# A change to a kernel

A Trainium2 kernel in raw Bass. Each change is traced through the code before it is run; then its result is given, and at the end why.

## The inputs

From the reference program:

~~~python
D_MODEL = 1024
BATCH = 1
SEQ = 1024
DEPTH = 1
D_MIX = D_MODEL
RWKV_HEADS = 8
RWKV_HEAD_DIM = 64
D_RWKV = RWKV_HEADS * RWKV_HEAD_DIM
DECAY_RANK = 64
ICLR_RANK = 64
GATE_RANK = 128
D_SHIFT = 3 * D_RWKV + DECAY_RANK + ICLR_RANK + GATE_RANK
S5_GROUP_CH = 16
D_S5 = D_MIX - D_RWKV
S5_GROUPS = D_S5 // S5_GROUP_CH
S5_STATE = 64
D_IN = D_SHIFT + D_S5
N_MEM = 256
XATTN_HEADS = 4
XATTN_HEAD_DIM = D_MODEL // XATTN_HEADS
N_EXPERT_GROUPS = 4
EXPERTS_PER_GROUP = 8
N_EXPERTS = N_EXPERT_GROUPS * EXPERTS_PER_GROUP
EXPERT_TOP_K = 2
D_EXPERT = 512
MOE_BLOCK = 128
RMS_EPS = 1e-6
GN_EPS = 64e-5
L2_EPS = 1e-12
kernel_name = "hybrid_rwkv7_s5_memxattn_hiermoe"
~~~

The reference program's inputs, by name, type and shape:

~~~text
x: float32 [1, 1024, 1024]
mem: float32 [1, 256, 1024]
norm_mix_w: float32 [1, 1024]
w_in: float32 [1, 1024, 2304]
mu_shift: float32 [1, 1792]
w0: float32 [1, 512]
w_decay_up: float32 [1, 64, 512]
a0: float32 [1, 512]
w_iclr_up: float32 [1, 64, 512]
w_gate_up: float32 [1, 128, 512]
k_k: float32 [1, 512]
k_a: float32 [1, 512]
r_k: float32 [1, 8, 64]
ln_x_w: float32 [1, 512]
ln_x_b: float32 [1, 512]
s5_lam_re: float32 [1, 32, 64]
s5_lam_im: float32 [1, 32, 64]
s5_log_dt: float32 [1, 32]
s5_b_re: float32 [1, 32, 64, 16]
s5_b_im: float32 [1, 32, 64, 16]
s5_c_re: float32 [1, 32, 16, 64]
s5_c_im: float32 [1, 32, 16, 64]
s5_d: float32 [1, 32, 16]
w_glu: float32 [1, 512, 512]
b_glu: float32 [1, 512]
w_mix_out: float32 [1, 1024, 1024]
norm_xattn_w: float32 [1, 1024]
norm_mem_w: float32 [1, 1024]
w_q: float32 [1, 1024, 1024]
w_k: float32 [1, 1024, 1024]
w_v: float32 [1, 1024, 1024]
w_o: float32 [1, 1024, 1024]
norm_moe_w: float32 [1, 1024]
w_router_group: float32 [1, 1024, 4]
b_router_group: float32 [1, 4]
w_router_expert: float32 [1, 4, 1024, 8]
b_router_expert: float32 [1, 4, 8]
w_exp_gate: float32 [1, 32, 1024, 512]
w_exp_up: float32 [1, 32, 1024, 512]
w_exp_down: float32 [1, 32, 512, 1024]
norm_final_w: float32 [1024]
~~~

## The kernel

This version passes the check below. Parts that the changes do not touch are left out, as marked.

~~~python
from contextlib import ExitStack
import concourse.bass as bass
import numpy as np
from concourse import mybir
F32 = mybir.dt.float32
I32 = mybir.dt.int32
U32 = mybir.dt.uint32
ALU = mybir.AluOpType
ACT = mybir.ActivationFunctionType
AX_X = mybir.AxisListType.X
ds = bass.ds
P = 128
D = 1024
T = 1024
KT = D // P
TT = T // P
HEADS, HD = 8, 64
J = HEADS * HD // P
CH = 64
NC = T // CH
N_SHIFT = 14
GROUPS, GC, NS = 32, 16, 64
PAIRS = GROUPS // 2
TAU = P // GC
SC = T // TAU
MEM = 256
XH = 4
NE, NG, EPG = 32, 4, 8
FE = 512
OVER = 2 * T // P - 1
SLOTS = (NE + OVER) * P
EPS = 1e-6
DECAY = float(np.exp(-0.5))
TWO_PI = 2.0 * np.pi
ROWS = {}
# ... lines 36 to 41 left out
NROWS = _at
def program(nc, I, out):
    ctx = ExitStack()
    with ctx:
        def sb(name, shape, dt=F32):
            return ctx.enter_context(nc.sbuf_tensor(name, shape, dt))
        sems = {}
        def sem(name):
            if name not in sems:
                sems[name] = ctx.enter_context(nc.semaphore(name))
            return sems[name]
        ONCE = {
# ... lines 54 to 59 left out
        def once(event):
            return next((name, events.index(event) + 1) for name, events in ONCE.items() if event in events)
        def reach(event):
            return sem(once(event)[0]), 1
        def reached(event):
            return sem(once(event)[0]), once(event)[1]
        arena = sb("arena", [P, 50 * 1024])
        def unit(a, n=1):
            return arena[:, a * 1024:(a + n) * 1024]
        ident = sb("ident", [P, P])
        ones = sb("ones", [P, P])
        blockones = sb("blockones", [P, P])
        pmask = sb("pmask", [P, P])
        strictU = sb("strictU", [P, P])
        lmask = sb("lmask", [P, 6, HD])
        lmask1T = sb("lmask1T", [P, HD])
        eye = sb("eye", [P, HD])
# ... lines 77 to 81 left out
        banks = [ctx.enter_context(nc.psum_tensor(f"bank{i}", [P, 512], F32)) for i in range(8)]
        def col(name, k=0):
            return pcol[:, ROWS[name][0] + k:ROWS[name][0] + k + 1]
        def cols(name):
            a, n = ROWS[name]
            return pcol[:, a:a + n]
        hT = unit(0, 8).rearrange("p (k t) -> p k t", k=KT)
        PT = unit(8, 14).rearrange("p (m t) -> p m t", m=N_SHIFT)
        uT = unit(22, 4).rearrange("p (j t) -> p j t", j=4)
        AR = unit(26, 8).rearrange("p (j c x) -> p j c x", j=J, c=NC)
        BK = unit(34, 8).rearrange("p (j c x) -> p j c x", j=J, c=NC)
        X = unit(26, 8).rearrange("p (i d) -> p i d", i=TT)
# ... lines 94 to 100 left out
        d_u = nc.dram_tensor("d_u", (4 * P, TAU, SC), F32).ap()
        d_z = nc.dram_tensor("d_z", (4 * P, TAU, SC), F32).ap()
        w_in = I["w_in"][0].rearrange("(k p) n -> p k n", p=P)
        sig, csum, gexp, ginv, gprev, kk, avec, tmp = (unit(42 + n) for n in range(8))
        gcol = sb("gcol", [P, NC, J])
# ... lines 106 to 108 left out
        Vt = unit(12, 4).rearrange("p (i c) -> p i c", i=TT)
        Gt = unit(1, 4).rearrange("p (i c) -> p i c", i=TT)
        rks = sb("rks", [P, TT, HEADS])
        Yt = unit(16, 4).rearrange("p (i c) -> p i c", i=TT)
        ARc = [unit(42 + s)[:, 0:512].rearrange("p (j x) -> p j x", j=J) for s in range(2)]
        BKz = [unit(44 + s).rearrange("p (h x) -> p h x", h=HEADS) for s in range(2)]
        UV = [unit(46)[:, 512 * s:512 * s + 512].rearrange("p (h v) -> p h v", h=HEADS) for s in range(2)]
        V0 = [unit(47)[:, 512 * s:512 * s + 512].rearrange("p (h v) -> p h v", h=HEADS) for s in range(2)]
        PM = unit(48).rearrange("p (h x) -> p h x", h=HEADS)
        BKT = unit(49)[:, 0:512].rearrange("p (j x) -> p j x", j=J)
        Zbd = unit(49)[:, 512:1024].rearrange("p (j x) -> p j x", j=J)
        LTbd = unit(5)[:, 0:512].rearrange("p (j x) -> p j x", j=J)
        TTbd = unit(5)[:, 512:1024].rearrange("p (j x) -> p j x", j=J)
        Xbd = unit(6)[:, 0:512].rearrange("p (j x) -> p j x", j=J)
        TS = unit(6)[:, 512:1024].rearrange("p (a j x) -> p a j x", a=2, j=J)
        Xst = unit(7)[:, 0:256].rearrange("p (j x) -> p j x", j=J)
        Qst = unit(7)[:, 256:512].rearrange("p (j x) -> p j x", j=J)
        Zst = unit(7)[:, 512:768].rearrange("p (j x) -> p j x", j=J)
        Ztmp = unit(7)[:, 768:1024].rearrange("p (j x) -> p j x", j=J)
# ... lines 128 to 140 left out
        KK = unit(12, 4)[0:16, :].rearrange("p (g x) -> p g x", g=GROUPS)
# ... lines 142 to 180 left out
        LG = unit(16)[:, 0:288].rearrange("p (i e) -> p i e", i=TT)
# ... lines 182 to 189 left out
        MS = unit(17)[:, 512:768].rearrange("p (i e) -> p i e", i=TT)
        MA = unit(17)[:, 768:1024].rearrange("p (i e) -> p i e", i=TT)
        RK = unit(46)[:, 0:256].rearrange("p (i e) -> p i e", i=TT)
        RT = unit(46)[:, 256:512].rearrange("p (i e) -> p i e", i=TT)
# ... lines 194 to 206 left out
        d_slot = nc.dram_tensor("d_slot", (SLOTS, 1), I32).ap()
        d_xn = nc.dram_tensor("d_xn", (T, D), F32).ap()
        d_y = nc.dram_tensor("d_y", (SLOTS, D), F32).ap()
        WG = [unit(a, 4).rearrange("p (k n) -> p k n", k=KT) for a in (26, 8)]
        WU = [unit(a, 4).rearrange("p (k n) -> p k n", k=KT) for a in (30, 12)]
        WD = [unit(a, 4).rearrange("p (k n) -> p k n", k=4) for a in (34, 38)]
# ... lines 213 to 224 left out
        def _(pool):
            n = [0]
            def step(ins):
                ins.then_inc(sem("pool_chain"), 1)
                n[0] += 1
                pool.wait_ge(sem("pool_chain"), n[0])
            def keep(view, op, base, pattern, cm, fill=0.0):
                step(pool.affine_select(out=view, in_=view, compare_op=op, fill=fill, base=base,
                                        pattern=pattern, channel_multiplier=cm))
# ... lines 234 to 267 left out
            for v in (unit(5), unit(6)[:, 0:512], unit(7)[:, 512:768], unit(44, 2), unit(47)[0:64, :], unit(49)[:, 512:1024]):
                step(pool.memset(v, 0.0))
            pool.sem_inc(*reach("bd_zero"))
            with pool.Fori(0, NC // 2) as cc:
                for s in range(2):
                    for lv in range(1, 6):
                        pool.wait_ge(sem("Xst_ready"), cc * 10 + (5 * s + lv))
                        pool.sem_inc(sem("pool_waits"), 1)
                        for p in range(2):
                            pool.tensor_copy(Xbd[64 * p:64 * p + 64, :, 64 * p:64 * p + 64],
                                             Xst[64 * p:64 * p + 64, :, :]).then_inc(sem("Xbd_ready"), 1)
            pool.wait_ge(sem("y_free"), 2 + NC)
# ... lines 280 to 297 left out
            def gather_block(s, n, ns, lead):
                idx_loaded, xb_loaded = (sem("idx_loaded0"), sem("xb_loaded0")) if s == 0 else (sem("idx_loaded1"), sem("xb_loaded1"))
                pool.wait_ge(sem("xT_ps"), n * 2 + 2 * lead)
                pool.dma_start(idx[s], d_slot[ds(n * P, P), :]).then_inc(idx_loaded, 16)
                pool.wait_ge(idx_loaded, ns * 16 + 16)
                pool.sem_inc(sem("pool_waits"), 1)
                pool.indirect_dma_start(xb[s], None, d_xn, bass.IndirectOffsetOnAxis(ap=idx[s], axis=0)).then_inc(xb_loaded, 16)
# ... lines 305 to 313 left out
            pool.sem_inc(sem("pool_waits"), 1)
# ... lines 315 to 322 left out
        def _(sp):
# ... lines 324 to 346 left out
            sp.dma_start(d_u.rearrange("(j p) a c -> p j (a c)", p=P), uT).then_inc(sem("u_stored"), 16)
            sp.wait_ge(*reached("bd_zero"))
            sp.wait_ge(sem("values_evac"), TT)
            with sp.Fori(0, NC // 2) as cc:
                for s in range(2):
                    staged = sem("staged0") if s == 0 else sem("staged1")
                    sp.wait_ge(sem("y_free"), cc * 2 + (s + 1))
                    c = cc * 2 + s
                    sp.dma_start(ARc[s], AR[:, :, ds(c, 1), :].rearrange("p j o x -> p j (o x)")).then_inc(staged, 16)
                    for p in range(2):
                        sp.dma_start(BKz[s][64 * p:64 * p + 64, p:HEADS:2, :],
                                     BK[64 * p:64 * p + 64, :, ds(c, 1), :].rearrange("p j o x -> p j (o x)")).then_inc(staged, 16)
                    for v in (UV, V0):
                        sp.dma_start(v[s][64:128, :, :], Vt[64 * s:64 * s + 64, ds(cc, 1), :].rearrange("p o (h v) -> p (o h) v", h=HEADS)
                                     ).then_inc(staged, 16)
            sp.wait_ge(sem("y_free"), 2 + NC)
            sp.wait_ge(sem("u_stored"), 16)
# ... lines 364 to 412 left out
            def load_expert(s, e, n, lead):
                g, u, d = (sem("wg0"), sem("wu0"), sem("wd0")) if s == 0 else (sem("wg1"), sem("wu1"), sem("wd1"))
                sp.wait_ge(sem("up_ps"), n + lead)
                sp.dma_start(WG[s], I["w_exp_gate"][0, ds(e, 1)].rearrange("o (p k) n -> p (o k) n", p=P)).then_inc(g, 16)
                sp.dma_start(WU[s], I["w_exp_up"][0, ds(e, 1)].rearrange("o (p k) n -> p (o k) n", p=P)).then_inc(u, 16)
                sp.wait_ge(sem("dn_ps"), n * 2 + 2 * lead)
                sp.dma_start(WD[s], I["w_exp_down"][0, ds(e, 1)].rearrange("o (p k) n -> p (o k) n", p=P)).then_inc(d, 16)
# ... lines 420 to 439 left out
        def norm_pe(pe, base, tiles):
            with pe.Fori(0, tiles // 2) as i:
                for s in range(2):
                    pe.wait_ge(sem("xs_ready"), i * 2 + (base + s + 1))
                    for q in range(2):
                        pe.wait_ge(sem("hT_ready"), i * 4 + (2 * base + 2 * s + q + 1))
                        for k in range(4):
                            t = pe.transpose(banks[4 + 2 * s + q][:, k * P:(k + 1) * P], xs[s][:, 4 * q + k, :], ident[:, :])
                        t.then_inc(sem("xsT_ps"), 1)
        @block.tensor
        def _(pe):
# ... lines 451 to 497 left out
            with pe.Fori(0, NC // 2) as cc:
                for s in range(2):
                    pe.wait_ge(sem("staged0") if s == 0 else sem("staged1"), cc * 80 + 80)
                    for h in range(HEADS):
                        m = pe.matmul(banks[h // 4][:, (h % 4) * P:(h % 4 + 1) * P], BKz[s][:, h, :], ARc[s][:, h // 2, :],
                                      start=True, stop=True)
                        if h % 4 == 3:
                            m.then_inc(sem("pm_ps"), 1)
                    for h in range(HEADS):
                        pe_out = banks[2][64 * (h % 2):64 * (h % 2) + 64, (h // 2) * 64:(h // 2) * 64 + 64]
                        m = pe.matmul(pe_out, ARc[s][:, h // 2, 0:64], BKz[s][:, h, 0:64], start=True, stop=True)
                    m.then_inc(sem("L_ps"), 1)
                    for j in range(J):
                        m = pe.matmul(banks[3][:, j * P:j * P + 64], BKz[s][:, 2 * j, :], ident[:, 0:64], start=True, stop=True)
                        m = pe.matmul(banks[3][:, j * P + 64:j * P + 128], BKz[s][:, 2 * j + 1, :], ident[:, 64:128], start=True, stop=True)
                    m.then_inc(sem("bkt_ps"), 1)
                    for lv in range(1, 6):
                        u = 5 * s + lv
                        pe.wait_ge(sem("TS_ready"), cc * 12 + (6 * s + lv))
                        for j in range(J):
                            m = pe.matmul(banks[4][:, j * 64:j * 64 + 64], LTbd[:, j, :], TS[:, 0, j, :], start=True, stop=True)
                        m.then_inc(sem("LxT_ps"), 1)
                        pe.wait_ge(sem("Xst_ready"), cc * 10 + u)
                        for j in range(J):
                            m = pe.matmul(banks[5][:, j * 64:j * 64 + 64], TTbd[:, j, :], Xst[:, j, :], start=True, stop=True)
                        pe.wait_ge(sem("Xbd_ready"), cc * 20 + 2 * u)
                        for j in range(J):
                            m = pe.matmul(banks[5][:, 256 + j * 64:256 + j * 64 + 64], Xbd[:, j, :], TS[:, 1, j, :], start=True, stop=True)
                        m.then_inc(sem("dT_ps"), 1)
                    pe.wait_ge(sem("Z_ready"), cc * 2 + (s + 1))
                    for h in range(HEADS):
                        o = banks[4][64 * (h % 2):64 * (h % 2) + 64, 256 + (h // 2) * 64:256 + (h // 2) * 64 + 64]
                        pe.matmul(o, ARc[s][:, h // 2, 0:64], Zbd[:, h // 2, 64 * (h % 2):64 * (h % 2) + 64], start=True, stop=False)
                        m = pe.matmul(o, PM[:, h, 0:64], V0[s][:, h, :], start=False, stop=True)
                    m.then_inc(sem("Q_ps"), 1)
                    pe.wait_ge(sem("y_free"), cc * 2 + (s + 1))
                    for j in range(J):
                        pe.matmul(banks[7][64 * s:64 * s + 64, j * P:(j + 1) * P], ARc[s][:, j, 64:128], Zbd[:, j, :],
                                  start=(j == 0), stop=False, skip_group_check=True)
                    pe.wait_ge(sem("TS_ready"), cc * 12 + (6 * s + 6))
                    pe.wait_ge(sem("Q_ready"), cc * 2 + (s + 1))
                    for j in range(J):
                        m = pe.matmul(banks[6][:, j * 64:j * 64 + 64], TTbd[:, j, :], Qst[:, j, :], start=True, stop=True)
                    m.then_inc(sem("U_ps"), 1)
                    pe.wait_ge(sem("U_ready"), cc * 4 + (2 * s + 2))
                    for h in range(HEADS):
                        o = banks[6][64 * (h % 2):64 * (h % 2) + 64, 256 + (h // 2) * 64:256 + (h // 2) * 64 + 64]
                        m = pe.matmul(o, BKT[:, h // 2, 64 * (h % 2):64 * (h % 2) + 64], UV[s][:, h, :], start=True, stop=True)
                    m.then_inc(sem("M_ps"), 1)
                    for h in range(HEADS):
                        m = pe.matmul(banks[7][64 * s:64 * s + 64, h * 64:h * 64 + 64], PM[:, h, 64:128], UV[s][:, h, :],
                                      start=False, stop=(h == HEADS - 1), skip_group_check=True)
                    m.then_inc(sem("y_ps"), 1)
            pe.wait_ge(*reached("ldrow_ready"))
# ... lines 552 to 663 left out
            def queries(t):
                for m in range(KT):
                    if m % 4 == 0:
                        pe.wait_ge(sem("qr_ready"), t * 2 + (m // 4 + 1))
                    for k in range(KT):
                        mm = pe.matmul(banks[m // 4][:, (m % 4) * P:(m % 4 + 1) * P], wq[:, k, m * P:(m + 1) * P], hB[:, k, ds(t * P, P)],
                                       start=(k == 0), stop=(k == KT - 1))
                    if m % 4 == 3:
                        mm.then_inc(sem("q_ps"), 1)
# ... lines 673 to 765 left out
        def norm_act(act, src, junk, base, tiles, use, stored=False, halves=None):
# ... lines 767 to 782 left out
        def _(act):
# ... lines 784 to 827 left out
            act.sem_inc(sem("y_free"), 2)
            with act.Fori(0, NC // 2) as cc:
                for s in range(2):
                    act.wait_ge(sem("PM_ready"), cc * 4 + (2 * s + 2))
                    act.wait_ge(*reached("bd_zero"))
                    for p in range(2):
                        a = act.activation(LTbd[64 * p:64 * p + 64, :, 64 * p:64 * p + 64],
                                           PM[0:64, :, 0:64].rearrange("s (j q) t -> s q j t", q=2)[:, p, :, :], ACT.Copy)
                        pass
                    for lv in range(6):
                        act.wait_ge(sem("TS_new"), cc * 12 + (6 * s + lv + 1))
                        for p in range(2):
                            a = act.activation(TTbd[64 * p:64 * p + 64, :, 64 * p:64 * p + 64], TS[64 * p:64 * p + 64, 1, :, :], ACT.Copy)
                        a.then_inc(sem("TS_ready"), 1)
                    act.wait_ge(sem("U_ps"), cc * 2 + (s + 1))
                    for p in range(2):
                        act.activation(UV[s][0:64, :, :].rearrange("s (j q) t -> s q j t", q=2)[:, p, :, :],
                                       banks[6][64 * p:64 * p + 64, 0:256].rearrange("s (j v) -> s j v", j=J), ACT.Copy).then_inc(sem("U_ready"), 1)
                    act.wait_ge(sem("y_ps"), cc * 2 + (s + 1))
                    act.activation(Yt[64 * s:64 * s + 64, ds(cc, 1), :].rearrange("p o c -> p (o c)"),
                                   banks[7][64 * s:64 * s + 64, :], ACT.Copy).then_inc(sem("Y_ready"), 1)
                    act.wait_ge(sem("Y_ready"), cc * 2 + (s + 1))
                    act.sem_inc(sem("y_free"), 1)
# ... lines 851 to 905 left out
            def queries_act(t, s):
                for h in range(2):
                    act.wait_ge(sem("q_ps"), t * 2 + (h + 1))
                    act.activation(qr[s][:, 4 * h:4 * h + 4, :].rearrange("p k t -> p (k t)"), banks[h][:, :], ACT.Copy).then_inc(sem("qr_ready"), 1)
# ... lines 910 to 984 left out
        def _(dve):
# ... lines 986 to 1047 left out
            dve.sem_inc(sem("Z_ready"), 1)
            heads = lambda m, n: m.rearrange("p (o x) -> p o x", o=1).to_broadcast((m.shape[0], n, m.shape[1]))
            with dve.Fori(0, NC // 2) as cc:
                for s in range(2):
                    dve.wait_ge(sem("y_free"), cc * 2 + (s + 2))
                    for q in range(2):
                        dve.wait_ge(sem("pm_ps"), cc * 4 + (2 * s + q + 1))
                        dve.tensor_tensor(PM[:, 4 * q:4 * q + 4, :], banks[q][:, :].rearrange("p (h x) -> p h x", h=4),
                                          heads(pmask[:, :], 4), ALU.mult).then_inc(sem("PM_ready"), 1)
                    dve.wait_ge(sem("L_ps"), cc * 2 + (s + 1))
                    dve.tensor_tensor(TS[:, 0, :, :], banks[2][:, 0:256].rearrange("p (j x) -> p j x", j=J), heads(lmask[:, 0, :], J), ALU.mult)
                    dve.wait_ge(sem("PM_ready"), cc * 4 + (2 * s + 2))
                    for p in range(2):
                        dve.tensor_tensor(TS[64 * p:64 * p + 64, 1, :, :], PM[0:64, p:HEADS:2, 0:64], heads(lmask1T[0:64, :], J), ALU.mult)
                    dve.drain()
                    dve.tensor_tensor(TS.rearrange("p a j x -> p (a j) x"), TS.rearrange("p a j x -> p (a j) x"), heads(eye[:, :], 2 * J), ALU.add).then_inc(sem("TS_new"), 1)
                    dve.wait_ge(sem("bkt_ps"), cc * 2 + (s + 1))
                    dve.tensor_copy(BKT.rearrange("p j x -> p (j x)"), banks[3][:, :])
                    for lv in range(1, 6):
                        dve.wait_ge(sem("LxT_ps"), cc * 10 + (5 * s + lv))
                        dve.tensor_tensor(Xst, banks[4][:, 0:256].rearrange("p (j x) -> p j x", j=J), heads(lmask[:, lv, :], J), ALU.mult).then_inc(sem("Xst_ready"), 1)
                        dve.wait_ge(sem("dT_ps"), cc * 10 + (5 * s + lv))
                        dve.wait_ge(sem("TS_new"), cc * 12 + (6 * s + lv))
                        v = TS.rearrange("p a j x -> p (a j x)")
                        dve.tensor_tensor(v, v, banks[5][:, :], ALU.add).then_inc(sem("TS_new"), 1)
                        dve.drain()
                    dve.wait_ge(sem("Q_ps"), cc * 2 + (s + 1))
                    dve.tensor_copy(Qst.rearrange("p j x -> p (j x)"), banks[4][:, 256:512]).then_inc(sem("Q_ready"), 1)
                    dve.wait_ge(sem("M_ps"), cc * 2 + (s + 1))
                    dve.tensor_tensor(Ztmp, Zst, banks[6][:, 256:512].rearrange("p (j x) -> p j x", j=J), ALU.add)
                    dve.drain()
                    g = gcol[:, ds(cc * 2 + s, 1), :].rearrange("p o j -> p (o j)").rearrange("p (j o) -> p j o", o=1)
                    dve.tensor_tensor(Zst, Ztmp, g.to_broadcast((P, J, 64)), ALU.mult)
                    for p in range(2):
                        gp = gcol[64 * p:64 * p + 64, ds(cc * 2 + s, 1), :].rearrange("p o j -> p (o j)").rearrange("p (j o) -> p j o", o=1)
                        m = dve.tensor_tensor(Zbd[64 * p:64 * p + 64, :, 64 * p:64 * p + 64], Ztmp[64 * p:64 * p + 64, :, :],
                                              gp.to_broadcast((64, J, 64)), ALU.mult)
                    m.then_inc(sem("Z_ready"), 1)
                    dve.drain()
# ... lines 1087 to 1089 left out
            def tt(o, a, b, op):
                dve.tensor_tensor(o, a, b, op)
                dve.drain()
            def tsc(o, a, s1, s2, o1, o2=None):
                if o2 is None:
                    dve.tensor_scalar(o, a, s1, None, o1)
                else:
                    dve.tensor_scalar(o, a, s1, s2, o1, o2)
                dve.drain()
            dve.wait_ge(sem("Y_ready"), NC)
# ... lines 1100 to 1123 left out
            A = a5
# ... lines 1125 to 1145 left out
            def cmul(o, a, b, t, conj=False):
                dve.tensor_tensor(t[0], a[0], b[0], ALU.mult)
                dve.tensor_tensor(t[1], a[1], b[1], ALU.mult)
                dve.tensor_tensor(t[2], a[0], b[1], ALU.mult)
                dve.tensor_tensor(t[3], a[1], b[0], ALU.mult)
                dve.drain()
                dve.tensor_tensor(o[0], t[0], t[1], ALU.add if conj else ALU.subtract)
                dve.tensor_tensor(o[1], t[2], t[3], ALU.subtract if conj else ALU.add)
                dve.drain()
# ... lines 1155 to 1175 left out
            def kq(v, k0, n, rev=False):
                return v[:, k0:k0 + n, :].rearrange("p k (q o) -> p q k o", o=1).to_broadcast((P, PAIRS, n, GC))
            def qx(v, n):
                return v.rearrange("p q (o x) -> p q o x", o=1).to_broadcast((P, PAIRS, n, GC))
# ... lines 1180 to 1298 left out
            def red(o, a, op):
                dve.tensor_reduce(o, a, AX_X, op)
                dve.drain()
            def first_of_max(o, best, a, n, iob, t):
                red(best, a, ALU.max)
                tt(t, a, c3(best, n), ALU.is_equal)
                tsc(t, t, -2.0 * EPG, None, ALU.mult)
                tt(t, t, b3(iob, n), ALU.add)
                red(o, t, ALU.min)
# ... lines 1308 to 1406 left out
def kernel(**inputs):
# ... lines 1408 to 1411 left out
    for name, value in inputs.items():
        a = np.ascontiguousarray(value)
        arrays["in_" + name] = a
        views[name] = nc.dram_tensor("in_" + name, a.shape, mybir.dt.from_np(a.dtype), kind="ExternalInput").ap()
    out = nc.dram_tensor("out_0_dram", (1, T, D), F32, kind="ExternalOutput").ap()
# ... lines 1417 to 1420 left out
~~~

## The check

Each version is built for the chip and then run in the instruction-level simulator with its race detector on. The run must end, and the outputs must be finite and agree with the reference within bounds. A version can fail by a data race, a semaphore race, a deadlock, NaN or inf, wrong values, a read of memory that it has not written, or a refusal by the build. The simulator fills memory that was never written with NaN and refuses most reads of bytes that still belong to an earlier tile.

## Change 1, to the kernel above

~~~diff
--- before.py
+++ after.py
@@ -40,7 +40,7 @@
     ROWS[_n] = (_at, _k)
     _at += _k
 NROWS = _at
-def program(nc, I, out):
+def program(nc, I, out, stop=99):
     ctx = ExitStack()
     with ctx:
         def sb(name, shape, dt=F32):
@@ -110,21 +110,33 @@
         Gt = unit(1, 4).rearrange("p (i c) -> p i c", i=TT)
         rks = sb("rks", [P, TT, HEADS])
         Yt = unit(16, 4).rearrange("p (i c) -> p i c", i=TT)
-        ARc = [unit(42 + s)[:, 0:512].rearrange("p (j x) -> p j x", j=J) for s in range(2)]
+        def half(u, i):
+            return unit(u + i // 2)[:, 512 * (i % 2):512 * (i % 2) + 512]
+        jx = lambda v: v.rearrange("p (j x) -> p j x", j=J)
+        ARc = [jx(half(42, i)) for i in range(4)]
         BKz = [unit(44 + s).rearrange("p (h x) -> p h x", h=HEADS) for s in range(2)]
-        UV = [unit(46)[:, 512 * s:512 * s + 512].rearrange("p (h v) -> p h v", h=HEADS) for s in range(2)]
-        V0 = [unit(47)[:, 512 * s:512 * s + 512].rearrange("p (h v) -> p h v", h=HEADS) for s in range(2)]
-        PM = unit(48).rearrange("p (h x) -> p h x", h=HEADS)
-        BKT = unit(49)[:, 0:512].rearrange("p (j x) -> p j x", j=J)
-        Zbd = unit(49)[:, 512:1024].rearrange("p (j x) -> p j x", j=J)
-        LTbd = unit(5)[:, 0:512].rearrange("p (j x) -> p j x", j=J)
-        TTbd = unit(5)[:, 512:1024].rearrange("p (j x) -> p j x", j=J)
-        Xbd = unit(6)[:, 0:512].rearrange("p (j x) -> p j x", j=J)
-        TS = unit(6)[:, 512:1024].rearrange("p (a j x) -> p a j x", a=2, j=J)
-        Xst = unit(7)[:, 0:256].rearrange("p (j x) -> p j x", j=J)
-        Qst = unit(7)[:, 256:512].rearrange("p (j x) -> p j x", j=J)
-        Zst = unit(7)[:, 512:768].rearrange("p (j x) -> p j x", j=J)
-        Ztmp = unit(7)[:, 768:1024].rearrange("p (j x) -> p j x", j=J)
+        BKT = [jx(half(46, i)) for i in range(4)]
+        UV = [half(48, i).rearrange("p (h v) -> p h v", h=HEADS) for i in range(2)]
+        V0 = [half(49, i).rearrange("p (h v) -> p h v", h=HEADS) for i in range(2)]
+        PM = [unit(8 + i).rearrange("p (h x) -> p h x", h=HEADS) for i in range(4)]
+        TTbd = [jx(half(5, 0)), jx(half(5, 1)), jx(half(20, 0)), jx(half(20, 1))]
+        LTbd = [jx(half(21, i)) for i in range(2)]
+        Xbd = [jx(half(22, i)) for i in range(2)]
+        TS = [half(23, i).rearrange("p (a j x) -> p a j x", a=2, j=J) for i in range(2)]
+        Xst = [jx(unit(24)[:, 256 * i:256 * i + 256]) for i in range(2)]
+        Qst = jx(unit(24)[:, 512:768])
+        Zbd = jx(unit(7)[:, 0:512])
+        Zst = jx(unit(7)[:, 512:768])
+        Ztmp = jx(unit(7)[:, 768:1024])
+        PIECES = {(1, 0): (0, 0), (1, 1): (0, 1), (2, 0): (0, 2), (2, 1): (0, 3),
+                  (3, 0): (1, 0), (3, 1): (1, 1), (4, 0): (1, 2), (4, 1): (1, 3)}
+        def pairs(eng, pair):
+            pair(eng, -1, 1, True, False)
+            with eng.Fori(0, 3) as i:
+                pair(eng, i * 2, 0, True, True)
+                pair(eng, i * 2 + 1, 1, True, True)
+            pair(eng, 6, 0, True, True)
+            pair(eng, 7, 1, False, True)
         gtmp = unit(42, 4)
         lnwb = unit(46)
         gstat = unit(47)[:, 0:192].rearrange("p (a g) -> p a g", a=3)
@@ -265,18 +277,11 @@
             pool.wait_ge(sem("elem_done"), J)
             pool.wait_ge(sem("values_evac"), TT)
             pool.wait_ge(sem("gates_evac"), 2 * TT)
-            for v in (unit(5), unit(6)[:, 0:512], unit(7)[:, 512:768], unit(44, 2), unit(47)[0:64, :], unit(49)[:, 512:1024]):
+            pool.wait_ge(sem("u_stored"), 16)
+            for v in (unit(5), unit(20, 3), unit(7)[:, 0:768], unit(44, 2), unit(49)[0:64, :]):
                 step(pool.memset(v, 0.0))
             pool.sem_inc(*reach("bd_zero"))
-            with pool.Fori(0, NC // 2) as cc:
-                for s in range(2):
-                    for lv in range(1, 6):
-                        pool.wait_ge(sem("Xst_ready"), cc * 10 + (5 * s + lv))
-                        pool.sem_inc(sem("pool_waits"), 1)
-                        for p in range(2):
-                            pool.tensor_copy(Xbd[64 * p:64 * p + 64, :, 64 * p:64 * p + 64],
-                                             Xst[64 * p:64 * p + 64, :, :]).then_inc(sem("Xbd_ready"), 1)
-            pool.wait_ge(sem("y_free"), 2 + NC)
+            pool.wait_ge(sem("Y_ready"), 2 + NC)
             step(pool.memset(Toe, 0.0))
             pool.sem_inc(*reach("toe_zero"))
             pool.wait_ge(sem("x_attn"), 4 + 2 * TT)
@@ -347,19 +352,30 @@
             sp.dma_start(d_u.rearrange("(j p) a c -> p j (a c)", p=P), uT).then_inc(sem("u_stored"), 16)
             sp.wait_ge(*reached("bd_zero"))
             sp.wait_ge(sem("values_evac"), TT)
-            with sp.Fori(0, NC // 2) as cc:
-                for s in range(2):
-                    staged = sem("staged0") if s == 0 else sem("staged1")
-                    sp.wait_ge(sem("y_free"), cc * 2 + (s + 1))
-                    c = cc * 2 + s
-                    sp.dma_start(ARc[s], AR[:, :, ds(c, 1), :].rearrange("p j o x -> p j (o x)")).then_inc(staged, 16)
-                    for p in range(2):
-                        sp.dma_start(BKz[s][64 * p:64 * p + 64, p:HEADS:2, :],
-                                     BK[64 * p:64 * p + 64, :, ds(c, 1), :].rearrange("p j o x -> p j (o x)")).then_inc(staged, 16)
+            def stage(p, par):
+                for h in range(2):
+                    c = p * 2 + h
+                    loaded = sem("ops_loaded0") if h == 0 else sem("ops_loaded1")
+                    sp.wait_ge(sem("bkt_ps"), c + 1)
+                    sp.wait_ge(sem("y_ps"), c + 1)
+                    for q in range(2):
+                        sp.dma_start(BKz[h][64 * q:64 * q + 64, q:HEADS:2, :],
+                                     BK[64 * q:64 * q + 64, :, ds(c, 1), :].rearrange("p j o x -> p j (o x)")).then_inc(loaded, 16)
+                    sp.dma_start(ARc[2 * par + h], AR[:, :, ds(c, 1), :].rearrange("p j o x -> p j (o x)")).then_inc(loaded, 16)
+            def stage_values(p):
+                for h in range(2):
+                    loaded = sem("uv_loaded0") if h == 0 else sem("uv_loaded1")
+                    sp.wait_ge(sem("y_ps"), p * 2 + (h + 3))
                     for v in (UV, V0):
-                        sp.dma_start(v[s][64:128, :, :], Vt[64 * s:64 * s + 64, ds(cc, 1), :].rearrange("p o (h v) -> p (o h) v", h=HEADS)
-                                     ).then_inc(staged, 16)
-            sp.wait_ge(sem("y_free"), 2 + NC)
+                        sp.dma_start(v[h][64:128, :, :], Vt[64 * h:64 * h + 64, ds(p, 1), :].rearrange("p o (h v) -> p (o h) v", h=HEADS)
+                                     ).then_inc(loaded, 16)
+            def stage_pair(sp, p, par, prep, state):
+                if prep:
+                    stage(p + 1, 1 - par)
+                if state:
+                    stage_values(p)
+            pairs(sp, stage_pair)
+            sp.wait_ge(sem("Y_ready"), 2 + NC)
             sp.wait_ge(sem("u_stored"), 16)
             sp.dma_start(lnwb[:, 0:512], I["ln_x_w"].to_broadcast((P, 512))).then_inc(sem("ln_loaded"), 16)
             sp.dma_start(lnwb[:, 512:1024], I["ln_x_b"].to_broadcast((P, 512))).then_inc(sem("ln_loaded"), 16)
@@ -495,59 +511,82 @@
             pe.wait_ge(sem("gates_evac"), 2 * TT)
             pe.wait_ge(sem("values_evac"), TT)
             pe.wait_ge(*reached("consts_b"))
-            with pe.Fori(0, NC // 2) as cc:
-                for s in range(2):
-                    pe.wait_ge(sem("staged0") if s == 0 else sem("staged1"), cc * 80 + 80)
-                    for h in range(HEADS):
-                        m = pe.matmul(banks[h // 4][:, (h % 4) * P:(h % 4 + 1) * P], BKz[s][:, h, :], ARc[s][:, h // 2, :],
-                                      start=True, stop=True)
-                        if h % 4 == 3:
-                            m.then_inc(sem("pm_ps"), 1)
-                    for h in range(HEADS):
-                        pe_out = banks[2][64 * (h % 2):64 * (h % 2) + 64, (h // 2) * 64:(h // 2) * 64 + 64]
-                        m = pe.matmul(pe_out, ARc[s][:, h // 2, 0:64], BKz[s][:, h, 0:64], start=True, stop=True)
-                    m.then_inc(sem("L_ps"), 1)
+            pe.wait_ge(*reached("bd_zero"))
+            pe.sem_inc(sem("bkt_ps"), 2)
+            pe.sem_inc(sem("y_ps"), 4)
+            def state_pe(p, par, h, piece):
+                c, q = p * 2 + h, 2 * par + h
+                if piece == 0:
+                    pe.wait_ge(sem("Z_ready"), c + 1)
+                    pe.wait_ge(sem("uv_loaded0") if h == 0 else sem("uv_loaded1"), p * 32 + 32)
+                    for x in range(HEADS):
+                        o = banks[5][64 * (x % 2):64 * (x % 2) + 64, (x // 2) * 64:(x // 2) * 64 + 64]
+                        pe.matmul(o, ARc[q][:, x // 2, 0:64], Zbd[:, x // 2, 64 * (x % 2):64 * (x % 2) + 64], start=True, stop=False)
+                        m = pe.matmul(o, PM[q][:, x, 0:64], V0[h][:, x, :], start=False, stop=True)
+                    m.then_inc(sem("Q_ps"), 1)
+                    pe.wait_ge(sem("Y_ready"), c + 1)
                     for j in range(J):
-                        m = pe.matmul(banks[3][:, j * P:j * P + 64], BKz[s][:, 2 * j, :], ident[:, 0:64], start=True, stop=True)
-                        m = pe.matmul(banks[3][:, j * P + 64:j * P + 128], BKz[s][:, 2 * j + 1, :], ident[:, 64:128], start=True, stop=True)
-                    m.then_inc(sem("bkt_ps"), 1)
-                    for lv in range(1, 6):
-                        u = 5 * s + lv
-                        pe.wait_ge(sem("TS_ready"), cc * 12 + (6 * s + lv))
-                        for j in range(J):
-                            m = pe.matmul(banks[4][:, j * 64:j * 64 + 64], LTbd[:, j, :], TS[:, 0, j, :], start=True, stop=True)
-                        m.then_inc(sem("LxT_ps"), 1)
-                        pe.wait_ge(sem("Xst_ready"), cc * 10 + u)
-                        for j in range(J):
-                            m = pe.matmul(banks[5][:, j * 64:j * 64 + 64], TTbd[:, j, :], Xst[:, j, :], start=True, stop=True)
-                        pe.wait_ge(sem("Xbd_ready"), cc * 20 + 2 * u)
-                        for j in range(J):
-                            m = pe.matmul(banks[5][:, 256 + j * 64:256 + j * 64 + 64], Xbd[:, j, :], TS[:, 1, j, :], start=True, stop=True)
-                        m.then_inc(sem("dT_ps"), 1)
-                    pe.wait_ge(sem("Z_ready"), cc * 2 + (s + 1))
-                    for h in range(HEADS):
-                        o = banks[4][64 * (h % 2):64 * (h % 2) + 64, 256 + (h // 2) * 64:256 + (h // 2) * 64 + 64]
-                        pe.matmul(o, ARc[s][:, h // 2, 0:64], Zbd[:, h // 2, 64 * (h % 2):64 * (h % 2) + 64], start=True, stop=False)
-                        m = pe.matmul(o, PM[:, h, 0:64], V0[s][:, h, :], start=False, stop=True)
-                    m.then_inc(sem("Q_ps"), 1)
-                    pe.wait_ge(sem("y_free"), cc * 2 + (s + 1))
+                        pe.matmul(banks[7][64 * h:64 * h + 64, j * P:(j + 1) * P], ARc[q][:, j, 64:128], Zbd[:, j, :],
+                                  start=(j == 0), stop=False, skip_group_check=True)
+                elif piece == 1:
+                    pe.wait_ge(sem("Q_ready"), c + 1)
+                    pe.wait_ge(sem("TS_ready"), p * 12 + (11 + h))
                     for j in range(J):
-                        pe.matmul(banks[7][64 * s:64 * s + 64, j * P:(j + 1) * P], ARc[s][:, j, 64:128], Zbd[:, j, :],
-                                  start=(j == 0), stop=False, skip_group_check=True)
-                    pe.wait_ge(sem("TS_ready"), cc * 12 + (6 * s + 6))
-                    pe.wait_ge(sem("Q_ready"), cc * 2 + (s + 1))
-                    for j in range(J):
-                        m = pe.matmul(banks[6][:, j * 64:j * 64 + 64], TTbd[:, j, :], Qst[:, j, :], start=True, stop=True)
+                        m = pe.matmul(banks[5][:, 256 + j * 64:256 + j * 64 + 64], TTbd[q][:, j, :], Qst[:, j, :], start=True, stop=True)
                     m.then_inc(sem("U_ps"), 1)
-                    pe.wait_ge(sem("U_ready"), cc * 4 + (2 * s + 2))
-                    for h in range(HEADS):
-                        o = banks[6][64 * (h % 2):64 * (h % 2) + 64, 256 + (h // 2) * 64:256 + (h // 2) * 64 + 64]
-                        m = pe.matmul(o, BKT[:, h // 2, 64 * (h % 2):64 * (h % 2) + 64], UV[s][:, h, :], start=True, stop=True)
+                elif piece == 2:
+                    pe.wait_ge(sem("U_ready"), c * 2 + 2)
+                    for x in range(HEADS):
+                        o = banks[6][64 * (x % 2):64 * (x % 2) + 64, (x // 2) * 64:(x // 2) * 64 + 64]
+                        m = pe.matmul(o, BKT[q][:, x // 2, 64 * (x % 2):64 * (x % 2) + 64], UV[h][:, x, :], start=True, stop=True)
                     m.then_inc(sem("M_ps"), 1)
-                    for h in range(HEADS):
-                        m = pe.matmul(banks[7][64 * s:64 * s + 64, h * 64:h * 64 + 64], PM[:, h, 64:128], UV[s][:, h, :],
-                                      start=False, stop=(h == HEADS - 1), skip_group_check=True)
+                else:
+                    for x in range(HEADS):
+                        m = pe.matmul(banks[7][64 * h:64 * h + 64, x * 64:x * 64 + 64], PM[q][:, x, 64:128], UV[h][:, x, :],
+                                      start=False, stop=(x == HEADS - 1), skip_group_check=True)
                     m.then_inc(sem("y_ps"), 1)
+            def prepare_pe(n, par, h, first):
+                c, q = n * 2 + h, 2 * par + h
+                pe.wait_ge(sem("ops_loaded0") if h == 0 else sem("ops_loaded1"), n * 48 + 48)
+                for x in range(HEADS):
+                    if x % 4 == 0:
+                        pe.wait_ge(sem("PM_ready"), c * 2 + (x // 4 + 1))
+                    m = pe.matmul(banks[x // 4][:, (x % 4) * P:(x % 4 + 1) * P], BKz[h][:, x, :], ARc[q][:, x // 2, :], start=True, stop=True)
+                    if x % 4 == 3:
+                        m.then_inc(sem("pm_ps"), 1)
+                for x in range(HEADS):
+                    o = banks[2][64 * (x % 2):64 * (x % 2) + 64, 256 * h + (x // 2) * 64:256 * h + (x // 2) * 64 + 64]
+                    m = pe.matmul(o, ARc[q][:, x // 2, 0:64], BKz[h][:, x, 0:64], start=True, stop=True)
+                m.then_inc(sem("L_ps"), 1)
+                if not first:
+                    pe.wait_ge(sem("TS_ready"), n * 12 + (h - 1))
+                for x in range(HEADS):
+                    m = pe.matmul(banks[3 + h][:, x * 64:x * 64 + 64], BKz[h][:, x, :], ident[:, 64 * (x % 2):64 * (x % 2) + 64], start=True, stop=True)
+                m.then_inc(sem("bkt_ps"), 1)
+            def pair_pe(pe, p, par, prep, state):
+                n, np_ = p + 1, 1 - par
+                if prep:
+                    for h in range(2):
+                        prepare_pe(n, np_, h, not state)
+                for lv in range(1, 6):
+                    for gap in range(2):
+                        for h in range(2 if prep else 0):
+                            if gap == 0:
+                                pe.wait_ge(sem("TS_ready"), n * 12 + (2 * lv - 1 + h))
+                                for j in range(J):
+                                    m = pe.matmul(banks[2][:, 256 * h + j * 64:256 * h + j * 64 + 64], LTbd[h][:, j, :], TS[h][:, 0, j, :], start=True, stop=True)
+                                m.then_inc(sem("X_ps"), 1)
+                            else:
+                                pe.wait_ge(sem("Xst_ready"), n * 10 + (2 * lv - 1 + h))
+                                for j in range(J):
+                                    pe.matmul(banks[3 + h][:, j * 64:j * 64 + 64], TTbd[2 * np_ + h][:, j, :], Xst[h][:, j, :], start=True, stop=True)
+                                pe.wait_ge(sem("Xbd_ready"), n * 10 + (2 * lv - 1 + h))
+                                for j in range(J):
+                                    m = pe.matmul(banks[3 + h][:, 256 + j * 64:256 + j * 64 + 64], Xbd[h][:, j, :], TS[h][:, 1, j, :], start=True, stop=True)
+                                m.then_inc(sem("D_ps"), 1)
+                        if state and (lv, gap) in PIECES:
+                            state_pe(p, par, *PIECES[lv, gap])
+            pairs(pe, pair_pe)
             pe.wait_ge(*reached("ldrow_ready"))
             pe.transpose(banks[0][:, 0:16], ldrow, ident[0:16, 0:16]).then_inc(*reach("dt_ps"))
             pe.wait_ge(sem("s5_loaded"), 96)
@@ -825,29 +864,43 @@
                 act.wait_ge(sem("tok_ps"), i + 1)
                 act.activation(Gt[:, i, :], banks[b + 1][:, :], ACT.Copy).then_inc(sem("gates_evac"), 1)
                 act.activation(rks[:, i, :], banks[b + 2][:, 0:8], ACT.Copy).then_inc(sem("gates_evac"), 1)
-            act.sem_inc(sem("y_free"), 2)
-            with act.Fori(0, NC // 2) as cc:
-                for s in range(2):
-                    act.wait_ge(sem("PM_ready"), cc * 4 + (2 * s + 2))
-                    act.wait_ge(*reached("bd_zero"))
-                    for p in range(2):
-                        a = act.activation(LTbd[64 * p:64 * p + 64, :, 64 * p:64 * p + 64],
-                                           PM[0:64, :, 0:64].rearrange("s (j q) t -> s q j t", q=2)[:, p, :, :], ACT.Copy)
-                        pass
-                    for lv in range(6):
-                        act.wait_ge(sem("TS_new"), cc * 12 + (6 * s + lv + 1))
-                        for p in range(2):
-                            a = act.activation(TTbd[64 * p:64 * p + 64, :, 64 * p:64 * p + 64], TS[64 * p:64 * p + 64, 1, :, :], ACT.Copy)
-                        a.then_inc(sem("TS_ready"), 1)
-                    act.wait_ge(sem("U_ps"), cc * 2 + (s + 1))
-                    for p in range(2):
-                        act.activation(UV[s][0:64, :, :].rearrange("s (j q) t -> s q j t", q=2)[:, p, :, :],
-                                       banks[6][64 * p:64 * p + 64, 0:256].rearrange("s (j v) -> s j v", j=J), ACT.Copy).then_inc(sem("U_ready"), 1)
-                    act.wait_ge(sem("y_ps"), cc * 2 + (s + 1))
-                    act.activation(Yt[64 * s:64 * s + 64, ds(cc, 1), :].rearrange("p o c -> p (o c)"),
-                                   banks[7][64 * s:64 * s + 64, :], ACT.Copy).then_inc(sem("Y_ready"), 1)
-                    act.wait_ge(sem("Y_ready"), cc * 2 + (s + 1))
-                    act.sem_inc(sem("y_free"), 1)
+            act.sem_inc(sem("Y_ready"), 2)
+            act.wait_ge(*reached("bd_zero"))
+            def diag(dst, src, event=None):
+                for q in range(2):
+                    a = act.activation(dst[64 * q:64 * q + 64, :, 64 * q:64 * q + 64], src(q), ACT.Copy)
+                a.then_inc(event, 1)
+            def pair_act(act, p, par, prep, state):
+                n, np_ = p + 1, 1 - par
+                for h in range(2 if prep else 0):
+                    q, c = 2 * np_ + h, n * 2 + h
+                    act.wait_ge(sem("PM_ready"), c * 2 + 4)
+                    diag(LTbd[h], lambda a: PM[q][0:64, a:HEADS:2, 0:64], sem("LTbd_ready"))
+                    act.wait_ge(sem("bkt_ps"), c + 3)
+                    act.activation(BKT[q].rearrange("p j x -> p (j x)"), banks[3 + h][:, :], ACT.Copy)
+                    act.wait_ge(sem("TS_new"), n * 12 + (h + 1))
+                    diag(TTbd[q], lambda a: TS[h][64 * a:64 * a + 64, 1, :, :], sem("TS_ready"))
+                for lv in range(1, 6):
+                    for gap in range(2):
+                        for h in range(2 if prep else 0):
+                            if gap == 0:
+                                act.wait_ge(sem("Xst_ready"), n * 10 + (2 * lv - 1 + h))
+                                diag(Xbd[h], lambda a: Xst[h][64 * a:64 * a + 64, :, :], sem("Xbd_ready"))
+                            else:
+                                act.wait_ge(sem("TS_new"), n * 12 + (2 * lv + 1 + h))
+                                diag(TTbd[2 * np_ + h], lambda a: TS[h][64 * a:64 * a + 64, 1, :, :], sem("TS_ready"))
+                        if state and (lv, gap) in PIECES:
+                            h, piece = PIECES[lv, gap]
+                            c = p * 2 + h
+                            if piece == 1:
+                                act.wait_ge(sem("U_ps"), c + 1)
+                                for q in range(2):
+                                    act.activation(UV[h][0:64, q:HEADS:2, :], jx(banks[5][64 * q:64 * q + 64, 256:512]), ACT.Copy).then_inc(sem("U_ready"), 1)
+                            elif piece == 3:
+                                act.wait_ge(sem("y_ps"), c + 5)
+                                act.activation(Yt[64 * h:64 * h + 64, ds(p, 1), :].rearrange("p o c -> p (o c)"),
+                                               banks[7][64 * h:64 * h + 64, :], ACT.Copy).then_inc(sem("Y_ready"), 1)
+            pairs(act, pair_act)
             act.wait_ge(*reached("gn_centred"))
             act.activation(gtmp, unit(16, 4), ACT.Square).then_inc(*reach("gn_sq"))
             act.wait_ge(*reached("gn_var"))
@@ -1047,43 +1100,61 @@
             dve.wait_ge(*reached("consts_b"))
             dve.sem_inc(sem("Z_ready"), 1)
             heads = lambda m, n: m.rearrange("p (o x) -> p o x", o=1).to_broadcast((m.shape[0], n, m.shape[1]))
-            with dve.Fori(0, NC // 2) as cc:
-                for s in range(2):
-                    dve.wait_ge(sem("y_free"), cc * 2 + (s + 2))
-                    for q in range(2):
-                        dve.wait_ge(sem("pm_ps"), cc * 4 + (2 * s + q + 1))
-                        dve.tensor_tensor(PM[:, 4 * q:4 * q + 4, :], banks[q][:, :].rearrange("p (h x) -> p h x", h=4),
-                                          heads(pmask[:, :], 4), ALU.mult).then_inc(sem("PM_ready"), 1)
-                    dve.wait_ge(sem("L_ps"), cc * 2 + (s + 1))
-                    dve.tensor_tensor(TS[:, 0, :, :], banks[2][:, 0:256].rearrange("p (j x) -> p j x", j=J), heads(lmask[:, 0, :], J), ALU.mult)
-                    dve.wait_ge(sem("PM_ready"), cc * 4 + (2 * s + 2))
-                    for p in range(2):
-                        dve.tensor_tensor(TS[64 * p:64 * p + 64, 1, :, :], PM[0:64, p:HEADS:2, 0:64], heads(lmask1T[0:64, :], J), ALU.mult)
-                    dve.drain()
-                    dve.tensor_tensor(TS.rearrange("p a j x -> p (a j) x"), TS.rearrange("p a j x -> p (a j) x"), heads(eye[:, :], 2 * J), ALU.add).then_inc(sem("TS_new"), 1)
-                    dve.wait_ge(sem("bkt_ps"), cc * 2 + (s + 1))
-                    dve.tensor_copy(BKT.rearrange("p j x -> p (j x)"), banks[3][:, :])
-                    for lv in range(1, 6):
-                        dve.wait_ge(sem("LxT_ps"), cc * 10 + (5 * s + lv))
-                        dve.tensor_tensor(Xst, banks[4][:, 0:256].rearrange("p (j x) -> p j x", j=J), heads(lmask[:, lv, :], J), ALU.mult).then_inc(sem("Xst_ready"), 1)
-                        dve.wait_ge(sem("dT_ps"), cc * 10 + (5 * s + lv))
-                        dve.wait_ge(sem("TS_new"), cc * 12 + (6 * s + lv))
-                        v = TS.rearrange("p a j x -> p (a j x)")
-                        dve.tensor_tensor(v, v, banks[5][:, :], ALU.add).then_inc(sem("TS_new"), 1)
-                        dve.drain()
-                    dve.wait_ge(sem("Q_ps"), cc * 2 + (s + 1))
-                    dve.tensor_copy(Qst.rearrange("p j x -> p (j x)"), banks[4][:, 256:512]).then_inc(sem("Q_ready"), 1)
-                    dve.wait_ge(sem("M_ps"), cc * 2 + (s + 1))
-                    dve.tensor_tensor(Ztmp, Zst, banks[6][:, 256:512].rearrange("p (j x) -> p j x", j=J), ALU.add)
-                    dve.drain()
-                    g = gcol[:, ds(cc * 2 + s, 1), :].rearrange("p o j -> p (o j)").rearrange("p (j o) -> p j o", o=1)
-                    dve.tensor_tensor(Zst, Ztmp, g.to_broadcast((P, J, 64)), ALU.mult)
-                    for p in range(2):
-                        gp = gcol[64 * p:64 * p + 64, ds(cc * 2 + s, 1), :].rearrange("p o j -> p (o j)").rearrange("p (j o) -> p j o", o=1)
-                        m = dve.tensor_tensor(Zbd[64 * p:64 * p + 64, :, 64 * p:64 * p + 64], Ztmp[64 * p:64 * p + 64, :, :],
-                                              gp.to_broadcast((64, J, 64)), ALU.mult)
-                    m.then_inc(sem("Z_ready"), 1)
-                    dve.drain()
+            dve.sem_inc(sem("PM_ready"), 2)
+            def prepare_dve(n, par, h, first):
+                c, q = n * 2 + h, 2 * par + h
+                dve.wait_ge(sem("y_ps"), c + 1)
+                for x in range(2):
+                    dve.wait_ge(sem("pm_ps"), c * 2 + (x + 1))
+                    dve.tensor_tensor(PM[q][:, 4 * x:4 * x + 4, :], banks[x][:, :].rearrange("p (h x) -> p h x", h=4),
+                                      heads(pmask[:, :], 4), ALU.mult).then_inc(sem("PM_ready"), 1)
+                if not first:
+                    dve.wait_ge(sem("TS_ready"), n * 12 + (h - 1))
+                dve.wait_ge(sem("L_ps"), c + 1)
+                dve.tensor_tensor(TS[h][:, 0, :, :], jx(banks[2][:, 256 * h:256 * h + 256]), heads(lmask[:, 0, :], J), ALU.mult)
+                dve.drain()
+                for x in range(2):
+                    dve.tensor_tensor(TS[h][64 * x:64 * x + 64, 1, :, :], PM[q][0:64, x:HEADS:2, 0:64], heads(lmask1T[0:64, :], J), ALU.mult)
+                dve.drain()
+                v = TS[h].rearrange("p a j x -> p (a j) x")
+                dve.tensor_tensor(v, v, heads(eye[:, :], 2 * J), ALU.add).then_inc(sem("TS_new"), 1)
+            def pair_dve(dve, p, par, prep, state):
+                n, np_ = p + 1, 1 - par
+                if prep:
+                    for h in range(2):
+                        prepare_dve(n, np_, h, not state)
+                for lv in range(1, 6):
+                    for gap in range(2):
+                        if gap == 1:
+                            dve.drain()
+                        for h in range(2 if prep else 0):
+                            if gap == 0:
+                                dve.wait_ge(sem("X_ps"), n * 10 + (2 * lv - 1 + h))
+                                dve.tensor_tensor(Xst[h], jx(banks[2][:, 256 * h:256 * h + 256]), heads(lmask[:, lv, :], J), ALU.mult).then_inc(sem("Xst_ready"), 1)
+                            else:
+                                dve.wait_ge(sem("D_ps"), n * 10 + (2 * lv - 1 + h))
+                                v = TS[h].rearrange("p a j x -> p (a j x)")
+                                dve.tensor_tensor(v, v, banks[3 + h][:, :], ALU.add).then_inc(sem("TS_new"), 1)
+                        if state and (lv, gap) in PIECES:
+                            h, piece = PIECES[lv, gap]
+                            c = p * 2 + h
+                            if piece == 0:
+                                dve.wait_ge(sem("Q_ps"), c + 1)
+                                dve.tensor_copy(Qst.rearrange("p j x -> p (j x)"), banks[5][:, 0:256]).then_inc(sem("Q_ready"), 1)
+                            elif piece == 2:
+                                dve.wait_ge(sem("M_ps"), c + 1)
+                                dve.drain()
+                                dve.tensor_tensor(Ztmp, Zst, jx(banks[6][:, 0:256]), ALU.add)
+                                dve.drain()
+                                gc = gcol[:, ds(c, 1), :].rearrange("p o j -> p (o j)").rearrange("p (j o) -> p j o", o=1)
+                                for x in range(2):
+                                    r = slice(64 * x, 64 * x + 64)
+                                    gx = gcol[64 * x:64 * x + 64, ds(c, 1), :].rearrange("p o j -> p (o j)").rearrange("p (j o) -> p j o", o=1)
+                                    m = dve.tensor_tensor(Zbd[r, :, 64 * x:64 * x + 64], Ztmp[r, :, :], gx.to_broadcast((64, J, 64)), ALU.mult)
+                                m.then_inc(sem("Z_ready"), 1)
+                                dve.tensor_tensor(Zst, Ztmp, gc.to_broadcast((P, J, 64)), ALU.mult)
+                dve.drain()
+            pairs(dve, pair_dve)
             act_y = unit(16, 4)
             Y3 = act_y.rearrange("p (g x) -> p g x", x=HD)
             bc = lambda v: v.rearrange("p (g o) -> p g o", o=1).to_broadcast((P, TT * HEADS, HD))
@@ -1096,7 +1167,7 @@
                 else:
                     dve.tensor_scalar(o, a, s1, s2, o1, o2)
                 dve.drain()
-            dve.wait_ge(sem("Y_ready"), NC)
+            dve.wait_ge(sem("Y_ready"), 2 + NC)
             dve.tensor_reduce(gstat[:, 0, :], Y3, AX_X, ALU.add)
             dve.drain()
             tsc(gstat[:, 0, :], gstat[:, 0, :], 1.0 / HD, None, ALU.mult)
~~~

### Trace

1. Hunks, in order.
- `program` gains `stop=99`; the printed code does not use it.
- Buffers: ARc moves to four halves of units 42-43, BKz stays in 44-45, BKT takes 46-47, UV 48, V0 49, PM 8-11. TTbd is in 5 and 20, LTbd 21, Xbd 22, TS 23, Xst/Qst 24, and Zbd/Zst/Ztmp 7. `PIECES` and `pairs` are new.
- Pool: waits `u_stored`, has a new memset list, loses its loop, and the Toe wait becomes `Y_ready`.
- SP: `stage` and `stage_values` use ops_loaded0/1 and uv_loaded0/1.
- PE: prepares pair p+1 in banks 0, 1, 2, 3, 4 and runs state for pair p in 5, 6, 7.
- ACT: block-diagonal copies, BKT, UV, Yt.
- DVE: PM, TS, Xst, Qst, Z. The final wait becomes `Y_ready` 18.

2. Order of pairs. The first call has p=-1, so n=0, np_=0. The Fori gives p=0..5 with parity 0,1, then p=6 parity 0, then p=7 parity 1 without prep. Pair n is prepared with parity n%2 and consumed as p=n with the same parity. All sixteen chunks appear once.

3. Do the seeds agree? `bkt_ps` starts at 2, `y_ps` 4, `PM_ready` 2, `Y_ready` 2, `Z_ready` 1. `stage` for chunk c waits `bkt_ps >= c+1`, meaning chunk c-2 has finished with BKz[h]. It also waits `y_ps >= c+1`, meaning chunk c-4 has finished with ARc[q]. For c=0 both are met by the seeds; for c=6 they mean chunks 4 and 2; for c=15, 13 and 11. These match the two and four slots.

4. DMA semaphores. Three DMAs give 48 per chunk, and PE waits `n * 48 + 48`. The next DMAs on that semaphore follow `bkt_ps` of c-2, after PE passed its wait, so the counts cannot mix. Values give 32 each, and `y_ps >= p*2+h+3` means c-2 is complete. That covers UV[h] and V0[h].

5. Levels. `TS_ready` makes 12 per pair: h0, h1, then two per level. At n=0, lv=1, PE waits 1 and 2; at n=3, lv=3 it waits 41 and 42. The state waits for 11 and 12 in its own pair. The guard before bank 3+h is `n * 12 + (h - 1)`, the last TTbd copy of that h. At n=1 this is 11 and 12. `X_ps`, `D_ps`, `Xst_ready` and `Xbd_ready` make ten per pair, matching the `n * 10` waits.

6. Deadlock? For pair p+1, `prepare_dve` needs y of chunks up to 2p-2 and 2p-1, finished in the preceding pair. SP stages p+1 before the values of p, and those staging waits need only bkt of pair p and y of pair p-1. Piece 0 of h=1 at (3,0) follows Z at DVE (2,1), itself fed by PE's piece 2 at (2,0+1 slots) in the same order. There is no cycle.

7. Memory reuse. Units 22-25 held uT; Pool waits `u_stored` before `bd_zero`, and PE's `y_ps` seed follows `bd_zero`, so DVE's writes to 23, 24 and PM in 8-11 come later. Zeros needed: TTbd 5 and 20, LTbd 21, Xbd 22, Zbd and Zst in 7[0:768], BKz, and V0 rows 0-63. All are in the list. V0 and UV rows 64-127 come by DMA, and UV rows 0-63 by ACT before `U_ready`. Whether a hidden line reads uT later is left out.

8. DVE on itself. TS plane 0, a drain, plane 1 from PM, a drain, then the eye add. A drain at each gap 1 separates TS and Xst revisions. Ztmp and Zst have drains between. Zbd is overwritten only after `M_ps`, which follows PE's reads of it. ACT's `LTbd_ready` has no waiter, but `TS_ready` comes from a later ACT instruction in the strict FIFO, and PE waits for that.

9. PSUM by bank. Banks 0 and 1: `PM_ready >= 2c+1` and 2c+2 hold PE until the previous evacuation. Bank 5: Q is copied before `Q_ready`, then U is written; U is read before `U_ready`, which precedes the next Q. Bank 6: the next M follows `Z_ready`. Bank 7: the two h use partitions 0-63 and 64-127, different quadrants, which the Trainium skill's PSUM page says may be accessed together. Banks 3 and 4 are private to h.

10. Bank 2 is shared by both h: `banks[2][:, 256 * h + j * 64:...]`. Does anything hold PE's write for h=1 while DVE reads h=0? Take n=0, lv=1, gap 0. PE waits `TS_ready` 1, writes columns 0-255 and raises `X_ps` to 1. Next it waits only `TS_ready` 2, then writes columns 256-511. DVE, on `X_ps >= 1`, reads `banks[2][:, 0:256]` into Xst[0]. `TS_ready` 2 comes from ACT's copy of the TS[1] made in `prepare_dve`, before this DVE read. So PE's h=1 write and DVE's h=0 read have no edge between them, on all 128 partitions. PE's first wait on `Xst_ready` comes after both X writes.

11. Is it met sooner? In `prepare_pe` at n=0, h=0 puts L in columns 0-255. For h=1 (c=1) PE waits `PM_ready` 3 and 4, the seed plus chunk 0's two PM writes. DVE issues those before its `L_ps >= 1` read of bank 2. After `PM_ready` 4, PE does bank 1 and then writes L of h=1 into columns 256-511. DVE is then free to be in its read of columns 0-255. No wait of PE refers to that read.

12. Do disjoint columns excuse it? The PSUM page says a collision goes by bank × 32-partition quadrant, whether the same bytes or disjoint columns are touched, and raises PSUM_COLLISION. The earlier code had one chunk at a time: bank 2 was written once per chunk, LxT in bank 4 was separated from Q by `Xst_ready` and later waits, and U and M in bank 6 by `U_ready`. So the pattern is new. Whether this detector judges by bank or only by bytes is not shown; by bytes the accesses are disjoint.

13. End of the scan. `Y_ready` 18 follows the last y evacuation. Unit 7 may still be written by DVE then, as Zst was before; Zbd joins it there. Toe's unit is left out. Any other waiter of `y_free` or `pool_waits` is also left out.

14. Weighing. Counts, slots, zeros and the drains close. The one fault found is bank 2 shared by two in-flight chunks, unordered between PE writes and DVE reads, first in the opening prepare and again at each level. The expected failure is a data race of the bank-conflict kind; the remaining doubt is whether the check counts disjoint columns.

Verdict before the run: it fails with a data race (chance of passing: 39 in 100).

### Result

The version failed with a data race.

~~~text
PsumBankConflict: PSUM bank conflict (core 0): PE WRITE(bank2) and the earlier DVE READ(bank2) both use PSUM bank 2, partitions 0-31, and nothing orders them: the earlier instruction is DVE instruction #123 and engine PE is only synchronized with DVE instructions through #122.
Prior Instruction I-5687 : DVE TensorTensor wait:S[L_ps]>=1 out=[dt.float32@arena_set+23552:[[51200, 128], [1, 256]]] in=[dt.float32@bank2_set:[[512, 128], [1, 256]], dt.float32@lmask_set:[[384, 128], [0, 4], [1, 64]]] op=AluOpType.mult 
Current Instruction I-1209 :  PE Matmult out=[dt.float32@bank2_set+256:[[512, 64], [1, 64]]] in=[dt.float32@arena_set+46080:[[51200, 128], [1, 64]], dt.float32@arena_set+43520:[[51200, 128], [1, 64]]] start_tensor_calc=True stop_tensor_calc=True tile_size=(128, 64) tile_position=(0, 0) 
~~~

## Trying a fix

Steps 10 and 11 found it. I-5687 is DVE #123, the `TS[0]` read of bank 2 columns 0-255; I-1209 is PE's L write for h=1 at `bank2_set+256`. PE knows DVE only through #122, the second PM write. The first X write of h=0 needs the same care against the L read of h=1.

~~~diff
--- before.py
+++ after.py
@@ -555,4 +555,6 @@
                     if x % 4 == 3:
                         m.then_inc(sem("pm_ps"), 1)
+                if h == 1:
+                    pe.wait_ge(sem("TS_new"), n * 12 + 1)
                 for x in range(HEADS):
                     o = banks[2][64 * (x % 2):64 * (x % 2) + 64, 256 * h + (x // 2) * 64:256 * h + (x // 2) * 64 + 64]
@@ -573,5 +575,7 @@
                         for h in range(2 if prep else 0):
                             if gap == 0:
-                                pe.wait_ge(sem("TS_ready"), n * 12 + (2 * lv - 1 + h))
+                                pe.wait_ge(sem("TS_ready"), n * 12 + max(2, 2 * lv - 1 + h))
+                                if h == 1:
+                                    pe.wait_ge(sem("Xst_ready"), n * 10 + (2 * lv - 1))
                                 for j in range(J):
                                     m = pe.matmul(banks[2][:, 256 * h + j * 64:256 * h + j * 64 + 64], LTbd[h][:, j, :], TS[h][:, 0, j, :], start=True, stop=True)
~~~

`TS_new` n*12+1 follows the L read of h=0, `TS_ready` n*12+2 follows that of h=1, and `Xst_ready` n*10+2*lv-1 is raised by the X read of h=0. The later levels of h=0 are covered by the `Xst_ready` wait of h=1 in gap 1. Each awaited step needs only PE work issued earlier, so no cycle appears. The pairs stay interleaved. The doubt left is in lines not printed: waiters of `y_free` or `pool_waits`, and reuse of units 20-25. Chance of passing: 77 in 100.

The patched version passed the check.

The run confirms that the three waits order the uses of bank 2. Their deadlock-free order and the rest of the schedule held in the same run, which was not on a chip; no hunk was tested alone. This cures the fault. It gives up some overlap inside a pair: L of h=1 waits for the eye add of h=0, later than the read itself, and each X of h=1 for `Xst[0]`. The pairs stay interleaved.

## Why change 1 failed

The rule that decides the case goes by bank and 32-partition quadrant, so disjoint columns do not excuse two engines with no order between them. It stands in the message and in the Trainium skill's PSUM page. Before the change one chunk was in flight, and PE's `TS_ready` waits in the level loop put the mask read of bank 2 before the next L write. If the two overlapped on a chip (not run), the skill says the collision raises an error and readers mostly get wrong data.

The trace in hindsight. Step 11 decided it, with `PM_ready` 4 and the read behind `L_ps >= 1`. Step 10's X pair in bank 2 is a second fault of the same kind, not named by the message; the patched version orders it with the `Xst_ready` wait. The trace missed a third place: at level 1 PE waits only `TS_ready` n*12+1 before the X write of h=0, which does not cover DVE's L read of h=1. The patched version waits there for n*12+2.
Step 6 is false in "Z at DVE (2,1), itself fed by PE's piece 2 at (2,0+1 slots)": `PIECES` has (2, 0): (0, 2), so DVE writes Z at (2,0), fed by PE's piece 2 at (2,0). The absence of a cycle still holds.
The result settles step 12's doubt: the detector goes by bank and partitions. Steps 7 and 13 left later users of uT, Toe, `y_free` and `pool_waits` to unprinted lines.

To carry over. When a change puts two chunks in flight and gives each half the columns of one PSUM bank, check every PE write for one chunk against the other chunk's evacuation by bank and quadrant, and find the wait that covers that exact read, not the instruction before it.
